# A change to a kernel

A Trainium2 kernel in Tile. Each change is traced through the code before it is run; then its result is given, and at the end why.

## The inputs

From the reference program:

~~~python
D_MODEL = 1024
BATCH = 1
SEQ = 512
DEPTH = 2
HEAD_DIM = 64
BLOCK = 128
A_HEADS = 8
A_KV_HEADS = 2
WINDOW = 128
B_HEADS = 8
FOX_BIAS_INIT = 3.0
C_HEADS = 8
IDX_HEADS = 4
IDX_DIM = 64
DSA_TOPK_MAX = 256
D_HEADS = 8
MLA_Q_RANK = 256
MLA_KV_RANK = 128
MLA_NOPE = 64
MLA_ROPE = 32
MLA_V = 64
ROPE_THETA = 10000.0
N_EXPERTS = 16
N_GROUPS = 4
EXPERTS_PER_GROUP = N_EXPERTS // N_GROUPS
TOPK_GROUPS = 1
TOPK_EXPERTS = 2
D_FF_EXPERT = 512
LN_EPS = 1e-5
RMS_EPS = 1e-6
ALPHA = (2 * DEPTH) ** 0.25
BETA = (8 * DEPTH) ** -0.25
N_EVEN = (DEPTH + 1) // 2
N_ODD = DEPTH // 2
MIX_WIDTH = A_HEADS * HEAD_DIM + B_HEADS * HEAD_DIM
EVEN_SIZES = (A_HEADS * HEAD_DIM, A_KV_HEADS * HEAD_DIM, A_KV_HEADS * HEAD_DIM,
              B_HEADS * HEAD_DIM, B_HEADS * HEAD_DIM, B_HEADS * HEAD_DIM, B_HEADS)
EVEN_VALUE_SLOTS = (2, 5)
ODD_VALUE_SLOTS = (2,)
kernel_name = 'hybrid_swa_fox_dsa_mla_grouped_moe_deepnorm'
_drawn_inputs = setup_inputs
def setup_inputs(seed: int = 0) -> dict:
    key = jax.random.key(seed)
    ks = jax.random.split(key, 20)
    nrm = lambda k, shape, scale: jax.random.normal(k, shape, jnp.float32) * scale
    even_in, odd_in = sum(EVEN_SIZES), sum(ODD_SIZES)
    ukv_scale = jnp.tile(jnp.concatenate([jnp.ones((MLA_NOPE,), jnp.float32),
                                          jnp.full((MLA_V,), BETA, jnp.float32)]), D_HEADS)
    return {
        'x': nrm(ks[0], (BATCH, SEQ, D_MODEL), 1.0),
        'even_w_in': nrm(ks[1], (N_EVEN, D_MODEL, even_in), D_MODEL ** -0.5) * _col_scale(EVEN_SIZES, EVEN_VALUE_SLOTS),
        'even_b_f': FOX_BIAS_INIT + nrm(ks[2], (N_EVEN, B_HEADS), 0.1),
        'even_sinks': nrm(ks[3], (N_EVEN, A_HEADS), 1.0),
        'odd_w_in': nrm(ks[4], (N_ODD, D_MODEL, odd_in), D_MODEL ** -0.5) * _col_scale(ODD_SIZES, ODD_VALUE_SLOTS),
        'odd_q_norm': 1.0 + nrm(ks[5], (N_ODD, MLA_Q_RANK), 0.02),
        'odd_kv_norm': 1.0 + nrm(ks[6], (N_ODD, MLA_KV_RANK), 0.02),
        'odd_w_uq': nrm(ks[7], (N_ODD, MLA_Q_RANK, D_HEADS * (MLA_NOPE + MLA_ROPE)), MLA_Q_RANK ** -0.5),
        'odd_w_ukv': nrm(ks[8], (N_ODD, MLA_KV_RANK, D_HEADS * (MLA_NOPE + MLA_V)), MLA_KV_RANK ** -0.5) * ukv_scale,
        'w_o': nrm(ks[9], (DEPTH, MIX_WIDTH, D_MODEL), MIX_WIDTH ** -0.5 * BETA),
        'ln_g': 1.0 + nrm(ks[10], (DEPTH, 2, D_MODEL), 0.02),
        'ln_b': nrm(ks[11], (DEPTH, 2, D_MODEL), 0.02),
        'router_w': nrm(ks[12], (D_MODEL, N_EXPERTS), D_MODEL ** -0.5),
        'router_b': nrm(ks[13], (N_EXPERTS,), 0.01),
        'moe_w_gate': nrm(ks[14], (DEPTH, N_EXPERTS, D_MODEL, D_FF_EXPERT), D_MODEL ** -0.5),
        'moe_w_up': nrm(ks[15], (DEPTH, N_EXPERTS, D_MODEL, D_FF_EXPERT), D_MODEL ** -0.5 * BETA),
        'moe_w_down': nrm(ks[16], (DEPTH, N_EXPERTS, D_FF_EXPERT, D_MODEL), D_FF_EXPERT ** -0.5 * BETA),
    }
def setup_inputs(seed=0):
    import zlib
    import numpy as np
    out = dict(_drawn_inputs(seed))
    spreads = {}
    factors = {'even_b_f': 56.952,
     'even_sinks': 5.367,
     'odd_q_norm': 8.0,
     'odd_kv_norm': 8.0,
     'odd_w_uq': 2.9}
    for name, (base, spread) in spreads.items():
        noise = np.random.default_rng([zlib.crc32(name.encode()), seed]).standard_normal(out[name].shape)
        drawn = base * np.exp(spread * noise) if base else spread * noise
        out[name] = jnp.asarray(drawn.astype(out[name].dtype))
    for name, factor in factors.items():
        out[name] = (out[name] * factor).astype(out[name].dtype)
    return out
~~~

## The kernel

This version passes the check below. Parts that the changes do not touch are left out, as marked.

~~~python
from contextlib import ExitStack
import numpy as np
import concourse.bass as bass
import concourse.tile as tile
from concourse import mybir
from concourse._compat import with_exitstack
F32 = mybir.dt.float32
F32R = mybir.dt.float32r
F16 = mybir.dt.float16
BF16 = mybir.dt.bfloat16
I32 = mybir.dt.int32
U32 = mybir.dt.uint32
AF = mybir.ActivationFunctionType
ALU = mybir.AluOpType
AX = mybir.AxisListType
PSUM = bass.MemoryType.PSUM
DRAM = bass.MemoryType.DRAM
D = 1024
S = 512
NT = 4
KD = 8
HD = 64
NE = 16
FF = 512
ALPHA = 4.0 ** 0.25
LN_EPS = 1e-5
RMS_EPS = 1e-6
NEG = -1.0e30
TAKEN = -3.0e38
CAP = 96
PSB = (2, 3, 2, 1)
W2 = 9
RING = 6
NRM = "D"
EVD = ""
LSP = "w"
LNT = "GHHV"
SGB = 2
OOB = 2048.0
def rope_tables():
    half = 16
    inv = np.float32(10000.0) ** (-np.arange(half, dtype=np.float32) / np.float32(half))
    ang = np.arange(S, dtype=np.float32)[:, None] * inv[None, :].astype(np.float32)
    return np.ascontiguousarray(
        np.concatenate([np.cos(ang), np.sin(ang)], axis=1).astype(np.float32))
@with_exitstack
def trunk_kernel(ctx: ExitStack, tc, x_in, even_w_in, even_b_f, even_sinks, odd_w_in,
                 odd_q_norm, odd_kv_norm, odd_w_uq, odd_w_ukv, w_o, ln_g, ln_b, router_w,
                 router_b, moe_w_gate, moe_w_up, moe_w_down, rope_cs, out, dbg=None):
    nc = tc.nc
    X1Q = nc.gpsimd
    V, A, G, T = nc.vector, nc.scalar, nc.gpsimd, nc.tensor
    dbg = dbg or {}
    def dump(name, ap):
        if name in dbg:
            nc.gpsimd.dma_start(dbg[name], ap)
    const = ctx.enter_context(tc.tile_pool(name="const", bufs=1))
    dram = ctx.enter_context(tc.tile_pool(name="dram", bufs=1, space=DRAM))
    ps = ctx.enter_context(tc.tile_pool(name="ps", bufs=1, space=PSUM))
    hl = ctx.enter_context(tc.tile_pool(name="hl", bufs=4))
    wp = ctx.enter_context(tc.tile_pool(name="wp", bufs=3))
    sm = ctx.enter_context(tc.tile_pool(name="sm", bufs=2))
    xo = ctx.enter_context(tc.tile_pool(name="xo", bufs=1))
    class Rows:
        def __init__(self, tag, dt=F32R):
            self.t = [xo.tile([128, 4, S], dt, name=f"{tag}{j}", tag=f"{tag}{j}") for j in range(2)]
        def __getitem__(self, k):
            return self.t[k // 4][:, k % 4, :]
    def ps_a():
        return ps.tile([128, 512], F32, name="ps_a", tag="a", bufs=PSB[0])
    def ps_s():
        return ps.tile([128, 512], F32, name="ps_s", tag="s", bufs=PSB[1])
    def ps_o():
        return ps.tile([128, 512], F32, name="ps_o", tag="o", bufs=PSB[3])
    def ps_t():
        return ps.tile([128, 512], F32, name="ps_t", tag="t", bufs=PSB[2])
    ndist = const.tile([128, 512], F32, name="ndist")
    G.iota(ndist, pattern=[[1, 512]], base=-384, channel_multiplier=-1, allow_small_or_imprecise_dtypes=True)
    jp = ndist[:, 384:512]
    ident = const.tile([128, 128], F32, name="ident")
    V.tensor_scalar(ident, jp, 0.0, None, op0=ALU.is_equal)
    tri = const.tile([128, 128], F32, name="tri")
    V.tensor_scalar(tri, jp, 0.0, None, op0=ALU.is_ge)
    tri16 = const.tile([128, 128], F16, name="tri16")
    V.tensor_scalar(tri16, jp, 0.0, None, op0=ALU.is_gt)
    ones = const.tile([128, 128], F32, name="ones")
    V.memset(ones, 1.0)
    ones16 = const.tile([128, 128], F16, name="ones16")
    V.memset(ones16, 1.0)
    cm = const.tile([128, 512], F32, name="cm")
    V.memset(cm[:, 0:384], 0.0)
    V.tensor_scalar(cm[:, 384:512], jp, 0.0, NEG, op0=ALU.is_gt, op1=ALU.mult)
    trib = const.tile([128, 128], BF16, name="trib")
    V.tensor_scalar(trib, jp, 0.0, NEG, op0=ALU.is_gt, op1=ALU.mult)
    idb = const.tile([128, 128], BF16, name="idb")
    V.tensor_scalar(idb, jp, 0.0, None, op0=ALU.is_equal)
    wbias = const.tile([128, 256], F32, name="wbias")
    V.tensor_scalar(wbias[:, 0:128], jp, 0.0, NEG, op0=ALU.is_le, op1=ALU.mult)
    V.tensor_copy(wbias[:, 128:256], cm[:, 384:512])
    V.tensor_tensor(out=wbias, in0=wbias, in1=ndist[:, 256:512], op=ALU.add)
    nslope = const.tile([128, 8], F32, name="nslope")
    islope = const.tile([128, 8], F32, name="islope")
    for h in range(8):
        V.memset(nslope[:, h:h + 1], -(2.0 ** -(h + 1)))
        V.memset(islope[:, h:h + 1], 2.0 ** (h + 1))
    slot1 = const.tile([128, CAP], F16, name="slot1")
    G.iota(slot1, pattern=[[1, CAP]], base=1, channel_multiplier=0, allow_small_or_imprecise_dtypes=True)
    io16 = const.tile([128, 16], F32, name="io16")
    G.iota(io16, pattern=[[1, 16]], base=0, channel_multiplier=0, allow_small_or_imprecise_dtypes=True)
    desc4 = const.tile([128, 4], F32, name="desc4")
    G.iota(desc4, pattern=[[-1, 4]], base=4, channel_multiplier=0, allow_small_or_imprecise_dtypes=True)
    recc = const.tile([128, NT, 2], F16, name="recc")
    G.iota(recc, pattern=[[128, NT], [0, 2]], base=-2048, channel_multiplier=1, allow_small_or_imprecise_dtypes=True)
    rw = const.tile([128, KD, NE], F32, name="rw")
    nc.sync.dma_start(rw, router_w.rearrange("(k p) e -> p k e", p=128))
    def bcast(dst, src, eng=None):
        (eng or nc.gpsimd).dma_start(dst, src.partition_broadcast(128))
    rb = const.tile([128, NE], F32, name="rb")
    bcast(rb, router_b)
    hold = [None]
    def wload(pieces, a, b):
        t = wp.tile([128, 2048], F32, name="wraw", tag="w")
        v = t[:, :a * b].rearrange("p (a b) -> p a b", a=a)
        for dst, src in pieces(v):
            if hold[0]:
                with tc.issue_after(hold[0].ins):
                    nc.sync.dma_start(dst, src)
            else:
                nc.sync.dma_start(dst, src)
        return v
    def unit(w, eng=V):
        a, n = w.shape[1], int(np.prod(w.shape[1:]))
        h = hl.tile([128, 1024], F32R, name="wh", tag="H")[:, :n].rearrange("p (a b) -> p a b", a=a)
        l = hl.tile([128, 1024], F32R, name="wl", tag="L")[:, :n].rearrange("p (a b) -> p a b", a=a)
        hv, lv = h, l
        if len(w.shape) == 4:
            hv, lv = (t.rearrange("p a (b c) -> p a b c", b=w.shape[2]) for t in (h, l))
        A.copy(hv, w)
        eng.tensor_tensor(out=lv, in0=w, in1=hv.bitcast(F32), op=ALU.subtract)
        return h, l
    def ksplit(w, n, eng=V):
        rows = []
        for u in range(w.shape[1] // n):
            h, l = unit(w[:, u * n:(u + 1) * n, :], eng)
            rows += [(h[:, j, :], l[:, j, :]) for j in range(n)]
        return rows
    def mm3(o, lh, ll, rh, rl, first, last):
        T.matmul(o, lh, rh, start=first, stop=False)
        T.matmul(o, lh, rl, start=False, stop=False)
        T.matmul(o, ll, rh, start=False, stop=last)
    def split_to(hdst, ldst, src):
        A.copy(hdst, src)
        V.tensor_tensor(out=ldst, in0=src, in1=hdst.bitcast(F32), op=ALU.subtract)
    def rsqrt(var, eps, n):
        v = sm.tile([128, n], F32, name="rs_v", tag=f"rs_v{n}")
        V.tensor_scalar(v, var, eps, None, op0=ALU.add)
        h = sm.tile([128, n], F32, name="rs_h", tag=f"rs_h{n}")
        V.tensor_scalar(h, v, -0.5, None, op0=ALU.mult)
        q = sm.tile([128, n], I32, name="rs_q", tag=f"rs_q{n}")
        V.tensor_scalar(q, v.bitcast(I32), -0.5, float(0x5F3759DF), op0=ALU.mult, op1=ALU.add)
        r = q.bitcast(F32)
        for _ in range(3):
            c = sm.tile([128, n], F32, name="rs_c", tag=f"rs_c{n}")
            if n == 1:
                V.scalar_tensor_tensor(out=c, in0=r, scalar=h, in1=r, op0=ALU.mult, op1=ALU.mult)
            else:
                V.tensor_tensor(out=c, in0=r, in1=r, op=ALU.mult)
                V.tensor_tensor(out=c, in0=c, in1=h, op=ALU.mult)
            r2 = sm.tile([128, n], F32, name="rs_r", tag=f"rs_r{n}", bufs=8)
            V.scalar_tensor_tensor(out=r2, in0=c, scalar=1.5, in1=r, op0=ALU.add, op1=ALU.mult)
            r = r2
        return r
    evac_n = [0]
    def evac(dst, src, act=None):
        evac_n[0] += 1
        if act if act is not None else evac_n[0] % 2:
            A.copy(dst, src)
        else:
            V.tensor_copy(dst, src)
    def ln_stats(sts):
        n = len(sts)
        mv = sm.tile([128, n, 2], F32, name="mv", tag=f"mv{n}")
        for j, st in enumerate(sts):
            V.bn_aggr(mv[:, j, :], st)
        return mv, rsqrt(mv[:, :, 1], LN_EPS, n)
    def ln_apply(y, mu, rs, gb, bb):
        V.scalar_tensor_tensor(out=y, in0=y, scalar=mu, in1=gb, op0=ALU.subtract, op1=ALU.mult)
        V.scalar_tensor_tensor(out=y, in0=y, scalar=rs, in1=bb, op0=ALU.mult, op1=ALU.add)
    def minus(mu, rs):
        nm = sm.tile([128, 1], F32, name="nmr", bufs=4)
        V.scalar_tensor_tensor(out=nm, in0=mu, scalar=-1.0, in1=rs, op0=ALU.mult, op1=ALU.mult)
        return nm
    def ln_apply_pool(y, mu, rs, gb, bb):
        A.activation(out=y, in_=y, func=AF.Identity, scale=rs, bias=minus(mu, rs))
        G.tensor_tensor(out=y, in0=y, in1=gb, op=ALU.mult)
        G.tensor_tensor(out=y, in0=y, in1=bb, op=ALU.add)
    xr = [const.tile([128, D], F32, name=f"xr{i}") for i in range(NT)]
    def transpose_x(i, XH, XL):
        for c in range(2):
            p = ps_t()
            for k in range(4):
                T.transpose(p[:, k * 128:(k + 1) * 128], xr[i][:, (c * 4 + k) * 128:(c * 4 + k + 1) * 128], ident)
            pv = p.rearrange("p (k t) -> p k t", k=4)
            split_to(XH.t[c][:, :, i * 128:(i + 1) * 128], XL.t[c][:, :, i * 128:(i + 1) * 128], pv)
    def proj_t(w, XH, XL, eng=V):
        h, l = unit(w, eng)
        o = ps_a()
        for k in range(KD):
            mm3(o, h[:, k, :], l[:, k, :], XH[k], XL[k], k == 0, k == KD - 1)
        return o
    def proj_n(rows, XH, XL, i, n):
        o = ps_a()
        for k in range(KD):
            mm3(o[:, :n], XH[k][:, i * 128:(i + 1) * 128], XL[k][:, i * 128:(i + 1) * 128],
                rows[k][0], rows[k][1], k == 0, k == KD - 1)
        return o
    HALF = (slice(0, 64), slice(64, 128))
    def copy_pool(dst, src):
        if src.dtype != F32:
            src = src.bitcast(F32)
        return G.tensor_scalar(dst, src, 1.0, 1.0, op0=ALU.mult, op1=ALU.mult)
    def stack_q(o, scales, dst):
        for h in range(2):
            a, b = HALF[h], HALF[1 - h]
            A.activation(out=dst[h][a], in_=o[a], func=AF.Copy, scale=scales[h])
            V.scalar_tensor_tensor(out=dst[h][b], in0=o[a], scalar=scales[h], in1=dst[h][a].bitcast(F32),
                                   op0=ALU.mult, op1=ALU.subtract)
    def stack_k(o, dup, low):
        for h in range(2):
            a, b = HALF[h], HALF[1 - h]
            A.copy(dup[h][a], o[a])
            ins = copy_pool(dup[h][b], dup[h][a])
            V.tensor_tensor(out=low[a], in0=o[a], in1=dup[h][a].bitcast(F32), op=ALU.subtract)
        return ins
    def logits(Sp, h, q, dup, low, more=False):
        T.matmul(Sp, q, dup, start=True, stop=False)
        T.matmul(Sp, q[HALF[h]], low[HALF[h]], start=False, stop=not more)
    def pair(n, get):
        if 2 * n <= 512:
            t = get()
            return [t[:, 0:n], t[:, n:2 * n]], [t[:, 0:2 * n]]
        v = [get()[:, 0:n] for _ in range(2)]
        return v, v
    def softmax(work, Sp, n, bias=None, slopes=None, sink=None, norm=V):
        pt, _ = pair(n, lambda: work.tile([128, 512], F32, name="p", tag="p"))
        mx = sm.tile([128, 2], F32, name="mx", bufs=4)
        sums = sm.tile([128, 2], F32, name="sums", bufs=4)
# ... lines 248 to 254 left out
        nm = sm.tile([128, 2], F32, name="nm", bufs=4)
# ... lines 256 to 259 left out
        if sink:
            es = sm.tile([128, 2], F32, name="es", bufs=4)
# ... lines 262 to 268 left out
        ri = sm.tile([128, 2], F32, name="ri", bufs=4)
# ... lines 270 to 273 left out
    def pv(work, pt, nb, O, i, vcols, br):
# ... lines 275 to 279 left out
        pT, pTa = pair(n, lambda: work.tile([128, 512], F32, name="pT", tag="pT", bufs=3))
# ... lines 281 to 289 left out
    def causal(S_, nb):
        T.matmul(S_[:, (nb - 1) * 128:nb * 128], idb, trib, start=False, stop=True)
    aff = const.tile([128, NT, NE], F32, name="aff")
    O = const.tile([128, NT, 2, NE], F16, name="O")
    M = const.tile([128, NT, NE], F16, name="M")
    gates = const.tile([128, NT, 2], F32, name="gates")
    idx = const.tile([128, NE], U32, name="idx")
    gslot = const.tile([128, NE], F32, name="gslot")
    def router_fold(l):
        gbT = const.tile([128, 2, KD], F32, name="gbT", tag="gbT")
        for j, src in enumerate((ln_g[l, 0], ln_b[l, 0])):
            nc.gpsimd.dma_start(gbT[:, j, :].unsqueeze(2), src.rearrange("(k p a) -> p k a", p=128, a=1))
        rwgb = const.tile([128, 2, KD, NE], F32, name="rwgb", tag="rwgb")
# ... lines 303 to 306 left out
        sc = const.tile([128, 2, NE], F32, name="rsc", tag="rsc")
# ... lines 308 to 312 left out
    def choose(u, t0, t1):
# ... lines 314 to 316 left out
        sel = sm.tile([128, NT, NE], F32, name="sel", bufs=1)[:, 0:n]
        V.tensor_tensor(out=sel, in0=aff[:, ts_], in1=rb.unsqueeze(1).to_broadcast([128, n, NE]), op=ALU.add)
        sg = sel.rearrange("p t (g j) -> p (t g) j", j=4)
        pr = sm.tile([128, 16, 6], F32, name="pr", bufs=1)[:, 0:4 * n]
# ... lines 321 to 324 left out
        gs = sm.tile([128, NT, 4], F32, name="gs")[:, 0:n]
        V.tensor_reduce(out=gs.rearrange("p t g -> p (t g)"), in_=pr, axis=AX.X, op=ALU.max)
        gm = sm.tile([128, NT], F32, name="gm")[:, 0:n]
# ... lines 328 to 330 left out
        gm2 = sm.tile([128, NT], F32, name="gm2")[:, 0:n]
# ... lines 332 to 335 left out
        m8 = sm.tile([128, NT, 8], F32, name="rm8", bufs=1)
        i8 = sm.tile([128, NT, 8], U32, name="ri8", bufs=1)
# ... lines 338 to 341 left out
        f8 = sm.tile([128, NT, 2], F32, name="rf8")[:, 0:n]
# ... lines 343 to 346 left out
    def weights():
        t = sm.tile([128, NT, 2, NE], F32, name="gt", tag="gt", bufs=1)
        V.tensor_tensor(out=t, in0=O, in1=aff.unsqueeze(2).to_broadcast([128, NT, 2, NE]), op=ALU.mult)
        a2 = sm.tile([128, NT, 2], F32, name="a2")
        V.tensor_reduce(out=a2, in_=t, axis=AX.X, op=ALU.add)
        as_ = sm.tile([128, NT], F32, name="as_")
        V.tensor_tensor(out=as_, in0=a2[:, :, 0], in1=a2[:, :, 1], op=ALU.add)
        V.reciprocal(as_, as_)
        V.tensor_tensor(out=gates, in0=a2, in1=as_.unsqueeze(2).to_broadcast([128, NT, 2]), op=ALU.mult)
    def slots(sl, oh0, t0, t1):
        pp = ps_s()
        n = t1 - t0
        T.matmul(pp[:, 0:n * NE], tri16, M[:, t0:t1].rearrange("p t e -> p (t e)"), start=True, stop=(t1 == 1))
        for j in range(1, t1):
            a = max(t0, j)
            T.matmul(pp[:, (a - t0) * NE:n * NE], ones16, M[:, a - j:t1 - j].rearrange("p t e -> p (t e)"),
                     start=False, stop=(j == t1 - 1))
        V.scalar_tensor_tensor(out=sl[:, t0:t1], in0=pp[:, 0:n * NE].rearrange("p (t e) -> p t e", e=NE), scalar=1.0,
                               in1=M[:, t0:t1], op0=ALU.add, op1=ALU.mult)
        return V.tensor_tensor(out=oh0[:, t0:t1], in0=slot1.unsqueeze(1).to_broadcast([128, n, CAP]),
                               in1=sl[:, t0:t1, 0:1].to_broadcast([128, n, CAP]), op=ALU.is_equal)
    def first_rows(ps2, oh0, t0, t1):
        for c in range(2):
            if t0 == 0:
                T.matmul(ps2[c][:, 0:4 * CAP], idb, cm[:, 0:2 * CAP].bitcast(BF16), start=True, stop=False)
            for k in range(4):
                for i in range(t0, t1):
                    T.matmul(ps2[c][:, k * CAP:(k + 1) * CAP], xr[i][:, (c * 4 + k) * 128:(c * 4 + k + 1) * 128],
                             oh0[:, i, :], start=False, stop=(i == NT - 1 and k == 3))
    def after_slots(sl, oht, flag):
        Of = O.rearrange("p t c e -> p (t c) e")
        R = sm.tile([128, NT * 2, NE], F16, name="R", bufs=1)
        V.tensor_tensor(out=R, in0=Of, in1=recc.rearrange("p t c -> p (t c)").unsqueeze(2).to_broadcast([128, 8, NE]), op=ALU.mult)
        t = sm.tile([128, NT, 2, NE], F32, name="pt", tag="gt", bufs=1)
        V.tensor_tensor(out=t, in0=O, in1=sl.unsqueeze(2).to_broadcast([128, NT, 2, NE]), op=ALU.mult)
        pos = sm.tile([128, NT * 2], F32, name="pos")
        V.tensor_reduce(out=pos, in_=t.rearrange("p t c e -> p (t c) e"), axis=AX.X, op=ALU.add)
        sp = ps_s()
        for j in range(NT * 2):
            oh = sm.tile([128, CAP], F16, name="oh", bufs=4)
# ... lines 387 to 390 left out
        for i in range(NT):
            eq = sm.tile([128, CAP], F32, name="eq")
# ... lines 393 to 400 left out
        og = sm.tile([128, NT * 2, NE], F32, name="og", tag="gt", bufs=1)
# ... lines 402 to 404 left out
        for j in range(NT * 2):
            eq = sm.tile([128, CAP], F32, name="eq")
# ... lines 407 to 409 left out
    def half_proj(chunk, oH, oL, g, i):
        o = ps_a()
        for k in range(4):
            ts_ = slice(i * 128, (i + 1) * 128)
            mm3(o, oH[4 * g + k][:, ts_], oL[4 * g + k][:, ts_], *chunk[k], k == 0, k == 3)
        return o
    def out_proj0(chunk_src, oH, oL, g):
        for c in range(2):
            rows = ksplit(wload(chunk_src(c, g), 4, 512), 2, G if "w" in LSP else V)
            for i in range(NT):
                ys = xr[i][:, c * 512:(c + 1) * 512]
                V.scalar_tensor_tensor(out=ys, in0=ys, scalar=ALPHA, in1=half_proj(rows, oH, oL, g, i),
                                       op0=ALU.mult, op1=ALU.add)
    def out_proj(l, chunk_src, oH, oL, g, x1d, work, main):
        lnt = wp.tile([128, 2, D], F32, name="lnt", tag="w")
# ... lines 425 to 427 left out
        sts = [sm.tile([128, 2, 6], F32, name="st", tag="st", bufs=6) for _ in range(NT)]
        if main:
            rwg, rsc = router_fold(l)
            u = sm.tile([128, NT, NE], F32, name="u", bufs=1)
            lgs = ps_s()[:, 0:2 * NT * NE].rearrange("p (c t e) -> p c t e", c=2, t=NT)
            sl = sm.tile([128, NT, NE], F32, name="sl", bufs=1)
            oh0 = work.tile([128, NT, CAP], F32, name="oh0")
        rows = [ksplit(wload(chunk_src(c, g), 4, 512), 2) for c in range(2)]
        def tile_y(i):
            for c in range(2):
# ... lines 438 to 440 left out
                if main:
# ... lines 442 to 444 left out
                    yT = work.tile([128, 512], F32, name="yT", tag="sg", bufs=2)
# ... lines 446 to 449 left out
        def tile_ln(i):
            mv, rs = ln_stats(sts[i:i + 1])
            if main:
                V.scalar_tensor_tensor(out=u[:, i, :], in0=lgs[:, 0, i, :], scalar=rs, in1=rsc, op0=ALU.mult, op1=ALU.add)
                V.scalar_tensor_tensor(out=u[:, i, :], in0=lgs[:, 1, i, :], scalar=rs, in1=u[:, i, :], op0=ALU.mult, op1=ALU.add)
            ln_apply_pool(xr[i], mv[:, 0, 0:1], rs, gb, bb)
            X1Q.dma_start(x1d[i * 128:(i + 1) * 128, :], xr[i])
# ... lines 457 to 473 left out
    def clear(yd, after):
        yv = yd.rearrange("(p r) d -> p (r d)", p=128).rearrange("p (a b) -> p a b", b=256)
        with tc.issue_after(after.ins):
            for a in range(0, 16, 8):
                nc.gpsimd.dma_start(yv[:, a:a + 8, :], cm[:, 0:256].unsqueeze(1).to_broadcast([128, 8, 256]))
    def even_mixer(yd):
        w = even_w_in[0].rearrange("(k p) c -> p k c", p=128)
        wo = w_o[0]
        with tc.tile_pool(name="ev", bufs=1) as ev, tc.tile_pool(name="evw", bufs=4) as work:
            XH = Rows("XH")
            XL = Rows("XL")
            sink = ev.tile([128, 8], F32, name="sink")
            bcast(sink, even_sinks[0])
            sinks = ev.tile([128, 8], F32, name="sinks")
            V.tensor_tensor(out=sinks, in0=sink, in1=islope, op=ALU.mult)
            bf = ev.tile([128, 8], F32, name="bf")
            bcast(bf, even_b_f[0])
            vt = ev.tile([128, NT, 640], F32, name="vt")
            z = ev.tile([128, NT, 8], F32, name="z")
            oR = ev.tile([128, 6, S], F32, name="oR")
            def q_tiles():
                return ev.tile([128, 4, S], F32R, name="qs", tag="qs", bufs=2)
            def k_tiles():
                t = ev.tile([128, 6, S], F32R, name="ks", tag="ks", bufs=2)
                return t[:, 0:4, :], t[:, 4:6, :]
            def cols(c0, n):
                return lambda v: [(v, w[:, :, c0:c0 + n])]
            def q_a(g):
                W = wload(lambda v: [(v[:, :, 0:128], w[:, :, g * 128:g * 128 + 128]),
# ... lines 503 to 513 left out
            def k_b(g):
                W = wload(cols(1280 + g * 256, 256), 8, 256)
                dup, low = k_tiles()
                for b in range(2):
                    stack_k(proj_t(W[:, :, b * 128:(b + 1) * 128], XH, XL), [dup[:, 2 * b + a, :] for a in range(2)],
                            low[:, b, :])
                return dup, low
            def q_b(g):
                W = wload(cols(768 + g * 256, 256), 8, 256)
                qs = q_tiles()
                for b in range(2):
                    stack_q(proj_t(W[:, :, b * 128:(b + 1) * 128], XH, XL), [0.125] * 2,
                            [qs[:, 2 * b + a, :] for a in range(2)])
                return qs
            def values(n, trans=False):
                rows = []
                for kh in range(2):
                    ks = slice(kh * 4, kh * 4 + 4)
                    if n == 0:
                        W = wload(lambda v: [(v[:, :, 0:128], w[:, ks, 640:768]),
                                             (v[:, :, 128:324], w[:, ks, 1792:1988])], 4, 324)
                    else:
                        W = wload(lambda v: [(v, w[:, ks, 1988:2312])], 4, 324)
# ... lines 537 to 548 left out
            def attn_a(b, qs):
                O = ps_o()
# ... lines 551 to 563 left out
            cc = ev.tile([128, NT, 8], F32, name="cc")
            cd = dram.tile([32, 128], F32, name="cd")
            def forget():
                az = ev.tile([128, 32], F32, name="az")
# ... lines 568 to 571 left out
                lf = ev.tile([128, NT, 8], F32, name="lf")
# ... lines 573 to 582 left out
                cts = ev.tile([32, 128], F32, name="cts")
                V.tensor_scalar(cts, ct[0:32, 0:128], -1.0, None, op0=ALU.mult)
                nc.gpsimd.dma_start(cd, cts)
            def attn_b(b, qs, ks, dst):
                ncb = []
                for h in range(2):
                    t = work.tile([128, S], F32, name="ncb", tag="ncb", bufs=2)
# ... lines 590 to 592 left out
                O = ps_o()
# ... lines 594 to 623 left out
            def wo_src(c, g):
                cs = slice(c * 512, c * 512 + 512)
                if g == 0:
                    return lambda v: [(v[0:64], wo[0:256, cs].rearrange("(k p) c -> p k c", p=64)),
                                      (v[64:128], wo[256:512, cs].rearrange("(k p) c -> p k c", p=64))]
                return lambda v: [(v, wo[512:1024, cs].rearrange("(k p) c -> p k c", p=128))]
# ... lines 630 to 637 left out
    def odd_mixer(yd=None):
        w = odd_w_in[0].rearrange("(k p) c -> p k c", p=128)
        wo = w_o[1]
        with tc.tile_pool(name="od", bufs=1) as od, tc.tile_pool(name="odw", bufs=4) as work:
            XH = Rows("XH")
            XL = Rows("XL")
            for i in range(NT):
                transpose_x(i, XH, XL)
            cst = od.tile([128, NT, 32], F32, name="cst")
            nc.gpsimd.dma_start(cst, rope_cs.rearrange("(t p) c -> p t c", p=128))
            qg = od.tile([128, 256], F32, name="qg")
            bcast(qg, odd_q_norm[0])
            kg = od.tile([128, 128], F32, name="kg")
            bcast(kg, odd_kv_norm[0])
            def rope(dst, x, i, nh, scl, tg):
                cb = cst[:, i, 0:16].unsqueeze(1).to_broadcast([128, nh, 16])
                sb = cst[:, i, 16:32].unsqueeze(1).to_broadcast([128, nh, 16])
                x1, x2 = x[:, :, 0:16], x[:, :, 16:32]
                t = [work.tile([128, nh, 16], F32, name=f"rp{tg}{j}", tag=f"rp{tg}{j}", bufs=1) for j in range(4)]
                for j, (a_, b_) in enumerate(((x1, cb), (x2, sb), (x1, sb), (x2, cb))):
                    V.scalar_tensor_tensor(out=t[j], in0=a_, scalar=scl, in1=b_, op0=ALU.mult, op1=ALU.mult)
                V.tensor_tensor(out=dst[:, :, 0:16], in0=t[0], in1=t[1], op=ALU.subtract)
                V.tensor_tensor(out=dst[:, :, 16:32], in0=t[2], in1=t[3], op=ALU.add)
# ... lines 661 to 665 left out
            vc = od.tile([128, NT, 64], F32, name="vc")
            wi = od.tile([128, NT, 4], F32, name="wi")
            dk = od.tile([96, 8, S], F32, name="dk")
            latq = [hl.tile([128, 1024], F32R, name="latq", tag=t).rearrange("p (k t) -> p k t", k=2) for t in ("H", "L")]
            latk = [hl.tile([128, 1024], F32R, name="latk", tag=t)[:, 0:512] for t in ("H", "L")]
            for i in range(NT):
# ... lines 672 to 674 left out
                sq = work.tile([128, S], F32, name="sq", tag="pT", bufs=3)
                ss = sm.tile([128, 2], F32, name="ss")
                A.activation(out=sq[:, 0:256], in_=o[:, 68:324], func=AF.Square, scale=256.0 ** -0.5, accum_out=ss[:, 0:1])
                A.activation(out=sq[:, 256:384], in_=o[:, 324:452], func=AF.Square, scale=128.0 ** -0.5, accum_out=ss[:, 1:2])
                rr = rsqrt(ss, RMS_EPS, 2)
                lat = work.tile([128, 512], F32, name="lat", tag="p")
                V.scalar_tensor_tensor(out=lat[:, 0:256], in0=o[:, 68:324], scalar=rr[:, 0:1], in1=qg,
                                       op0=ALU.mult, op1=ALU.mult)
                V.scalar_tensor_tensor(out=lat[:, 256:384], in0=o[:, 324:452], scalar=rr[:, 1:2], in1=kg,
                                       op0=ALU.mult, op1=ALU.mult)
                rope(lat[:, 384:416].unsqueeze(1), o[:, 452:484].unsqueeze(1), i, 1, 1.0, "k")
                p = ps_t()
                for j in range(3):
                    T.transpose(p[:, j * 128:(j + 1) * 128], lat[:, j * 128:(j + 1) * 128], ident)
                T.transpose(p[0:96, 384:512], lat[:, 320:416], ident)
                pvw = p.rearrange("p (k t) -> p k t", k=4)
                ts_ = slice(i * 128, (i + 1) * 128)
                split_to(latq[0][:, :, ts_], latq[1][:, :, ts_], pvw[:, 0:2, :])
                split_to(latk[0][:, ts_], latk[1][:, ts_], pvw[:, 2, :])
                A.copy(dk[64:96, 0, ts_], pvw[64:96, 3, :])
            rep_ = copy_pool(dk[64:96, 1:8, :], dk[64:96, 0:1, :].to_broadcast([32, 7, S]))
            if yd is not None:
                clear(yd, rep_)
            kc = od.tile([128, 2, S], F32R, name="kc")
            ki = od.tile([128, 2, S], F32R, name="ki", tag="ki")
            o = proj_t(wload(lambda v: [(v[:, :, 0:64], w[:, :, 512:576]), (v[:, :, 64:128], w[:, :, 896:960])], 8, 128), XH, XL)
            for h, t in enumerate((kc, ki)):
                a, b = HALF[h], HALF[1 - h]
                split_to(t[a, 0, :], t[a, 1, :], o[a])
                copy_pool(t[b], t[a])
            W = wload(lambda v: [(v, w[:, :, 640:896])], 8, 256)
            def q_tiles():
                return od.tile([128, 4, S], F32R, name="qs", tag="qs", bufs=2)
            qi = q_tiles()
            for b in range(2):
                stack_q(proj_t(W[:, :, b * 128:(b + 1) * 128], XH, XL), [1.0] * 2, [qi[:, 2 * b + h, :] for h in range(2)])
            score = {}
            for i in range(1, NT):
                n = (i + 1) * 128
                s_ = od.tile([128, n], F32, name=f"sc{i}")
                score[i] = s_
                for b in range(2):
                    Sp = [ps_s()[:, 0:n] for _ in range(2)]
                    for h in range(2):
                        logits(Sp[h], h, qi[:, 2 * b + h, i * 128:(i + 1) * 128], ki[:, 0, :n], ki[:, 1, :n])
                    for h in range(2):
                        rl = work.tile([128, S], F32, name="rl", tag="p")
                        A.activation(out=rl[:, :n], in_=Sp[h], func=AF.Relu, scale=0.125)
                        V.scalar_tensor_tensor(out=s_, in0=rl[:, :n], scalar=wi[:, i, 2 * b + h:2 * b + h + 1],
                                               in1=(cm[:, 512 - n:512] if 2 * b + h == 0 else s_),
                                               op0=ALU.mult, op1=ALU.add)
            sc = 96.0 ** -0.5
            rows = ksplit(wload(lambda v: [(v, odd_w_uq[0].rearrange("(k p) c -> p k c", p=128))], 2, 768), 1)
            dq = od.tile([96, 8, S], F32, name="dq")
            for i in range(NT):
                ts_ = slice(i * 128, (i + 1) * 128)
                for c in range(2):
                    cs = slice(c * 384, (c + 1) * 384)
                    o = ps_a()
                    for k in range(2):
                        mm3(o[:, :384], latq[0][:, k, ts_], latq[1][:, k, ts_], rows[k][0][:, cs], rows[k][1][:, cs],
                            k == 0, k == 1)
                    ov = o[:, :384].rearrange("p (h d) -> p h d", h=4)
                    qn = work.tile([128, 512], F32, name="qn", tag="p")[:, 0:384].rearrange("p (h d) -> p h d", h=4)
                    A.activation(out=qn[:, :, 0:64], in_=ov[:, :, 0:64], func=AF.Copy, scale=sc)
                    rope(qn[:, :, 64:96], ov[:, :, 64:96], i, 4, sc, "q")
                    p = ps_t()[0:96, :].rearrange("p (h t) -> p h t", h=4)
                    for h in range(4):
                        T.transpose(p[:, h, :], qn[:, h, :], ident)
                    A.copy(dq[:, 4 * c:4 * c + 4, ts_], p)
            W = wload(lambda v: [(v[:, 0, :], odd_w_ukv[0])], 1, 1024)
            Wv = W[:, 0, :].rearrange("p (h a c) -> p a h c", h=8, a=2)
            vd = od.tile([128, 4, S], F32, name="vd")
            uk = [t.rearrange("p h c -> p (h c)") for t in unit(Wv[:, 0])]
            uv = [t.rearrange("p h c -> p (h c)") for t in unit(Wv[:, 1])]
            for b in range(4):
                o = ps_a()
                bs = slice(b * 128, (b + 1) * 128)
                mm3(o, uk[0][:, bs], uk[1][:, bs], latk[0], latk[1], True, True)
                for h in range(2):
                    A.copy(dk[0:64, 2 * b + h, :], o[HALF[h]])
            for i in range(NT):
                o = ps_a()
                ts_ = slice(i * 128, (i + 1) * 128)
                mm3(o, latk[0][:, ts_], latk[1][:, ts_], uv[0], uv[1], True, True)
                A.copy(vd[:, i, :], o)
            def top_keys(i, rounds):
                for _ in range(rounds):
                    m8 = sm.tile([128, 8], F32, name="m8", tag=f"m8{i}")
                    V.max(m8, score[i])
                    V.match_replace(score[i], m8, score[i], TAKEN)
            def key_bias(i):
                V.tensor_scalar(score[i], score[i], TAKEN, NEG, op0=ALU.not_equal, op1=ALU.mult)
                n = (i + 1) * 128
                V.tensor_tensor(out=score[i], in0=score[i], in1=ndist[:, 512 - n:512], op=ALU.add)
            qc = {}
            def q_c(g):
                W = wload(lambda v: [(v, w[:, :, g * 256:(g + 1) * 256])], 8, 256)
                qc[g] = q_tiles()
                for b in range(2):
                    stack_q(proj_t(W[:, :, b * 128:(b + 1) * 128], XH, XL, G if "q" in LSP else V),
                            [0.125 * 2.0 ** (4 * g + 2 * b + a + 1) for a in range(2)],
                            [qc[g][:, 2 * b + a, :] for a in range(2)])
            def attn_d(b, dst):
                O = ps_o()
                for i in range(NT):
                    nb = i + 1
                    n = nb * 128
                    qs = slice(i * 128, (i + 1) * 128)
                    Sp = [ps_s()[:, 0:n] for _ in range(2)]
                    for h in range(2):
                        T.matmul(Sp[h], dq[:, 2 * b + h, qs], dk[:, 2 * b + h, :n], start=True, stop=False)
                        causal(Sp[h], nb)
                    pt = softmax(work, Sp, n, norm=G if "D" in NRM else V)
                    pv(work, pt, nb, O, i, lambda j, h: vd[:, j, (2 * b + h) * 64:(2 * b + h) * 64 + 64], "D")
                dst(O)
            def attn_c(b):
                O = ps_o()
                for i in range(NT):
                    nb = i + 1
                    n = nb * 128
                    Sp = [ps_s()[:, 0:n] for _ in range(2)]
                    for h in range(2):
                        logits(Sp[h], h, qc[b // 2][:, 2 * (b % 2) + h, i * 128:(i + 1) * 128], kc[:, 0, :n], kc[:, 1, :n])
                    pt = softmax(work, Sp, n, [score[i] if i else wbias[:, 128:256]] * 2,
                                 ([2.0 ** -(2 * b + 1), 2.0 ** -(2 * b + 2)], nslope[:, 2 * b:2 * b + 2]), norm=G if "C" in NRM else V)
                    pv(work, pt, nb, O, i, lambda j, h: vc[:, j, :], "C")
                split_to(oH[b], oL[b], O)
            oR = od.tile([128, 2, S], F32, name="oR", tag="ki")
            attn_d(0, lambda O: A.copy(oR[:, 0, :], O))
            q_c(0)
            attn_d(1, lambda O: A.copy(oR[:, 1, :], O))
            q_c(1)
            oH = Rows("XH")
            oL = Rows("XL")
            def wo_src(c, g):
                return lambda v: [(v, wo[g * 512:(g + 1) * 512, c * 512:(c + 1) * 512].rearrange("(k p) c -> p k c", p=128))]
            for b in range(2, 4):
                attn_d(b, lambda O: split_to(oH[4 + b], oL[4 + b], O))
            for b in range(2):
                split_to(oH[4 + b], oL[4 + b], oR[:, b, :])
            for rnd in range(16):
                for i in range(1, NT):
                    top_keys(i, 1)
            for i in range(1, NT):
                key_bias(i)
            for b in range(2):
                attn_c(b)
            out_proj0(wo_src, oH, oL, 1)
            for b in range(2, 4):
                attn_c(b)
            return wo_src, oH, oL, 0
    def moe(l, mo, sl, ps2, routed, x1d, yd, flag, finish):
        nload = [0]
        xg_of = {}
        def spare(nm):
            return mo.tile([128, 2048], F32, name=nm, tag="sp", bufs=W2 - RING)
        def wload2(pieces, a, b):
            n = nload[0]
            nload[0] += 1
            if n < W2 - RING:
                t = spare("wraw4")
            elif W2 <= n < W2 + 3:
                t = wp.tile([128, 2048], F32, name="wraw", tag="w")
            elif n == W2 + 3:
                t = xo.tile([128, 2048], F32, name="wraw3", tag="XH1")
            else:
                t = mo.tile([128, 2048], F32, name="wraw2", tag="w2", bufs=RING)
            v = t.rearrange("p (a b) -> p a b", a=a)
            for dst, src in pieces(v):
                hold[0] = nc.sync.dma_start(dst, src)
            return v
        m1 = xo.tile([128, 2, D], F32, name="m1", tag="XH0")
        m2 = xo.tile([128, 2, D], F32R, name="m2", tag="XL0")
        m3 = xo.tile([128, 2, D], F32, name="m3", tag="XL1")
        xgs, yos = [m1[:CAP, j, :] for j in range(2)], [m3[:CAP, j, :] for j in range(2)]
        gH, gL = (m2[:, j, 0:KD * CAP].rearrange("p (k t) -> p k t", k=KD) for j in range(2))
        sts = [sm.tile([128, 2, 6], F32, name="st", tag="st", bufs=6) for _ in range(NT)]
        def gather(e):
            if len(xgs) == 2 and nload[0] > W2 + 3:
                m4 = xo.tile([128, 2, D], F32, name="m4", tag="XH1")
                xgs.extend(m4[:CAP, j, :] for j in range(2))
            xg_of[e] = xgs.pop(0)
            G.indirect_dma_start(out=xg_of[e], out_offset=None, in_=x1d[:, :],
                                 in_offset=bass.IndirectOffsetOnAxis(ap=idx[:CAP, e:e + 1], axis=0),
                                 bounds_check=S - 1, oob_is_err=False)
        def rows_in(e):
            xg = xg_of.pop(e)
            xgs.append(xg)
            for c in range(2):
                p = ps_t()
                for k in range(4):
                    T.transpose(p[:, k * CAP:(k + 1) * CAP], xg[:, (c * 4 + k) * 128:(c * 4 + k + 1) * 128],
                                ident[:CAP, :CAP])
                put_rows(c, p)
        def put_rows(c, p):
            split_to(gH[:, c * 4:c * 4 + 4, :].rearrange("p k t -> p (k t)"),
                     gL[:, c * 4:c * 4 + 4, :].rearrange("p k t -> p (k t)"), p[:, 0:4 * CAP])
        def up(e, wsrc):
            o = ps_s()
            wv = wsrc[l, e].rearrange("(k p) f -> p k f", p=128)
            for c in range(2):
                rows = ksplit(wload2(lambda v: [(v, wv[:, c * 4:c * 4 + 4, :])], 4, 512), 2)
                for k in range(4):
                    mm3(o[:CAP], gH[:, c * 4 + k, :], gL[:, c * 4 + k, :], rows[k][0], rows[k][1],
                        c == 0 and k == 0, c == 1 and k == 3)
            return o
        def act(g, u):
            sg = mo.tile([128, FF], F32, name="sg", tag="sg", bufs=SGB)[:CAP]
            A.activation(out=sg, in_=g[:CAP], func=AF.Silu)
            V.tensor_tensor(out=sg, in0=sg, in1=u[:CAP], op=ALU.mult)
            return sg
        def hidden(sg):
            p = ps_t()
            for k in range(4):
                T.transpose(p[:, k * CAP:(k + 1) * CAP], sg[:, k * 128:(k + 1) * 128], ident[:CAP, :CAP])
            hH = mo.tile([128, 4, CAP], F32R, name="hH", tag="hH")
            hL = mo.tile([128, 4, CAP], F32R, name="hL", tag="hL")
            split_to(hH.rearrange("p k t -> p (k t)"), hL.rearrange("p k t -> p (k t)"), p[:, 0:4 * CAP])
            return hH, hL
        def down_load(e):
            dv = moe_w_down[l, e].rearrange("(k p) d -> p k d", p=128)
            return [wload2(lambda v: [(v, dv[:, :, c * 512:(c + 1) * 512])], 4, 512) for c in range(2)]
        def down(raw, hH, hL):
            for c in range(2):
                cs = slice(c * 512, (c + 1) * 512)
                rows = ksplit(raw[c], 2)
                o = ps_a()
                for k in range(4):
                    mm3(o[:CAP], hH[:, k, :], hL[:, k, :], rows[k][0], rows[k][1], k == 0, k == 3)
                yield c, cs, o
        def scatter(e, hH, hL):
            for c, cs, o in down(down_load(e), hH, hL):
                A.activation(out=yos[e % 2][:, cs], in_=o[:CAP], func=AF.Copy, scale=gslot[:CAP, e:e + 1])
            G.indirect_dma_start(out=yd[:, :], out_offset=bass.IndirectOffsetOnAxis(ap=idx[:CAP, e:e + 1], axis=0),
                                 in_=yos[e % 2], in_offset=None, bounds_check=S - 1, oob_is_err=False, compute_op=ALU.add)
        last = NE - 1
        queue = list(range(3, NE))
        sg = h = None
        for c in range(2):
            put_rows(c, ps2[c])
        oht = mo.tile([CAP, S], F32R, name="oht")
        after_slots(sl, oht, flag)
        for e in (1, 2):
            gather(e)
        for e in range(NE):
            g = up(e, moe_w_gate)
            if sg:
                h = hidden(sg)
            if e == last:
                scatter(e - 1, *h)
            u = up(e, moe_w_up)
            sg = act(g, u)
            if e < last:
                rows_in(e + 1)
                while xgs and len(queue):
                    gather(queue.pop(0))
                if h:
                    scatter(e - 1, *h)
        raw = down_load(last)
        lnt = spare("lnt").rearrange("p (c d) -> p c d", c=2)
        gb, bb = lnt[:, 0, :], lnt[:, 1, :]
        bcast(gb, ln_g[l, 1])
        bcast(bb, ln_b[l, 1])
        for i in range(0, NT, 2):
            yy = spare("yy").rearrange("p (c d) -> p c d", c=2)
            nc.sync.dma_start(yy, yd.rearrange("(a c p) d -> a p c d", c=2, p=128)[i // 2])
            for c in range(2):
                V.scalar_tensor_tensor(out=xr[i + c], in0=xr[i + c], scalar=ALPHA, in1=yy[:, c, :], op0=ALU.mult, op1=ALU.add)
        halves = []
        gl = gslot[:CAP, last:last + 1]
        for c, cs, o in down(raw, *hidden(sg)):
            yH, yL = (m2[:CAP, j, cs] for j in range(2))
            A.activation(out=yH, in_=o[:CAP], func=AF.Copy, scale=gl)
            V.scalar_tensor_tensor(out=yL, in0=o[:CAP], scalar=gl, in1=yH.bitcast(F32), op0=ALU.mult, op1=ALU.subtract)
            halves.append((yH, yL))
        for i in range(NT):
            for c in range(2):
                cs = slice(c * 512, (c + 1) * 512)
                q = ps_s()
                for j in range(2):
                    T.matmul(q, oht[:, i * 128:(i + 1) * 128], halves[c][j], start=(j == 0), stop=(j == 1))
                V.tensor_tensor(out=xr[i][:, cs], in0=q, in1=xr[i][:, cs], op=ALU.add)
                V.bn_stats(sts[i][:, c, :], xr[i][:, cs])
            mv, rs = ln_stats(sts[i:i + 1])
            A.activation(out=xr[i], in_=xr[i], func=AF.Identity, scale=rs, bias=minus(mv[:, 0, 0:1], rs))
            for c in range(2):
                cs = slice(c * 512, (c + 1) * 512)
                x = xr[i][:, cs]
                m, a = {"G": (G, G), "V": (V, V), "M": (G, V), "H": ((G, G), (V, V))[c]}[LNT[i]]
                m.tensor_tensor(out=x, in0=x, in1=gb[:, cs], op=ALU.mult)
                a.tensor_tensor(out=x, in0=x, in1=bb[:, cs], op=ALU.add)
            finish(i)
    def dense_moe(l, finish):
        with tc.tile_pool(name="de", bufs=1) as de:
            gd = dram.tile([NE, S], F32, name=f"gd{l}")
            xt = Rows("XH", F32)
            lgs = de.tile([128, NT, NE], F32, name="dlg")
            for i in range(NT):
                for c in range(2):
                    p = ps_t()
                    for k in range(4):
                        T.transpose(p[:, k * 128:(k + 1) * 128],
                                    xr[i][:, (c * 4 + k) * 128:(c * 4 + k + 1) * 128], ident)
                    A.copy(xt.t[c][:, :, i * 128:(i + 1) * 128], p.rearrange("p (k t) -> p k t", k=4))
                lg = ps_t()
                for k in range(KD):
                    T.matmul(lg[:, 0:NE], xt[k][:, i * 128:(i + 1) * 128], rw[:, k, :], start=(k == 0), stop=(k == KD - 1))
                A.copy(lgs[:, i, :], lg[:, 0:NE])
                A.activation(out=xr[i], in_=xr[i], func=AF.Copy, scale=ALPHA)
            choose(lgs, 0, NT)
            weights()
            g2 = de.tile([128, NT, 2, NE], F32, name="dg2")
            V.tensor_tensor(out=g2, in0=O, in1=gates.unsqueeze(3).to_broadcast([128, NT, 2, NE]), op=ALU.mult)
            V.tensor_tensor(out=g2[:, :, 0, :], in0=g2[:, :, 0, :], in1=g2[:, :, 1, :], op=ALU.add)
            for i in range(NT):
                p = ps_t()
                T.transpose(p[0:NE, 0:128], g2[:, i, 0, :], ident)
                gt = de.tile([NE, 128], F32, name=f"dgt{i}")
                A.copy(gt, p[0:NE, 0:128])
                nc.sync.dma_start(gd[:, i * 128:(i + 1) * 128], gt)
            with tc.For_i(0, NE, 1) as e:
                wg = de.tile([128, KD, FF], F32, name="dwg")
                wu = de.tile([128, KD, FF], F32, name="dwu")
                wd = de.tile([128, 4, D], F32, name="dwd")
                ge = de.tile([128, NT], F32, name="dge")
# ... lines 1001 to 1005 left out
                hT = de.tile([128, 4, S], F32, name="dhT")
# ... lines 1007 to 1022 left out
            gb = de.tile([128, D], F32, name="dlng")
            bb = de.tile([128, D], F32, name="dlnb")
            bcast(gb, ln_g[l, 1])
            bcast(bb, ln_b[l, 1])
            for i in range(NT):
                st = sm.tile([128, 2, 6], F32, name="st", tag="st", bufs=6)
# ... lines 1029 to 1033 left out
    def write_out(i):
        nc.sync.dma_start(out[0, i * 128:(i + 1) * 128, :], xr[i])
    flags = const.tile([128, 2], F32, name="flags")
    def x_load(i):
        nc.sync.dma_start(xr[i], x_in[0, i * 128:(i + 1) * 128, :])
    x1d0 = dram.tile([S, D], F32, name="x1d0")
    x1d1 = dram.tile([S, D], F32, name="x1d1")
    yd0 = dram.tile([S, D], F32, name="yd0")
    yd1 = dram.tile([S, D], F32, name="yd1")
    def layer(l, mixer, x1d, yd, finish):
        proj = mixer(yd)
        with tc.tile_pool(name="mo", bufs=1) as mo:
            sl, ps2, routed = out_proj(l, *proj, x1d, mo, True)
            for i in range(NT):
                dump(f"x1_{l}_{i}", xr[i])
            moe(l, mo, sl, ps2, routed, x1d, yd, flags[:, l:l + 1], finish)
# ... lines 1050 to 1053 left out
    most = const.tile([128, 1], I32, name="most")
# ... lines 1055 to 1064 left out
_INS = ['x', 'even_w_in', 'even_b_f', 'even_sinks', 'odd_w_in', 'odd_q_norm', 'odd_kv_norm', 'odd_w_uq',
        'odd_w_ukv', 'w_o', 'ln_g', 'ln_b', 'router_w', 'router_b', 'moe_w_gate', 'moe_w_up', 'moe_w_down']
_OUTS = [((1, 512, 1024), 'float32')]
def kernel(**inputs):
# ... lines 1069 to 1074 left out
    for name, a in given.items():
        arrays[f"in_{name}_dram"] = a
        args.append(nc.dram_tensor(f"in_{name}_dram", a.shape, mybir.dt.from_np(a.dtype), kind="ExternalInput").ap())
    for i, (shape, dtype) in enumerate(_OUTS):
        dt = mybir.dt.from_np(np.dtype(dtype))
        args.append(nc.dram_tensor(f"out_{i}_dram", shape, dt, kind="ExternalOutput").ap())
# ... lines 1081 to 1086 left out
~~~

## The check

Each version is built for the chip and then run in the instruction-level simulator with its race detector on. The run must end, and the outputs must be finite and agree with the reference within bounds. A version can fail by a data race, a semaphore race, a deadlock, NaN or inf, wrong values, a read of memory that it has not written, or a refusal by the build. The simulator fills memory that was never written with NaN and refuses most reads of bytes that still belong to an earlier tile. Tile gives a tile its slot at its first write; tiles of one tag take their slots in the order in which the code first writes them, while other ready work may be reordered; a deadlock over slots is found when the kernel is built. The race detector takes semaphore waits and drains, with what follows from them, as order. Queue order serves between TensorE's matmuls and transposes, except in the row-tile case below; on another engine it does not order a compute instruction's write after an earlier compute instruction's read, whatever the distance. It also counts as data races, when nothing orders them, two engines on one PSUM bank and 32-partition quadrant, reads included; two matmuls from different row tiles of one tiling mode into one bank and quadrant; and two Pool instructions in which different Q7 cores both read or both write the same 16 partitions, the cores being counted from each operand's start partition. A wait on an engine's compute instruction covers its earlier compute instructions. Most reads of SBUF or PSUM bytes last written under another tensor's name are refused, padding included.

## Change 1, to the kernel above

~~~diff
--- before.py
+++ after.py
@@ -31,6 +31,7 @@
 PSB = (2, 3, 2, 1)
 W2 = 9
 RING = 6
+RNDS = (3, 0)
 NRM = "D"
 EVD = ""
 LSP = "w"
@@ -57,7 +58,7 @@
     const = ctx.enter_context(tc.tile_pool(name="const", bufs=1))
     dram = ctx.enter_context(tc.tile_pool(name="dram", bufs=1, space=DRAM))
     ps = ctx.enter_context(tc.tile_pool(name="ps", bufs=1, space=PSUM))
-    hl = ctx.enter_context(tc.tile_pool(name="hl", bufs=4))
+    hl = ctx.enter_context(tc.tile_pool(name="hl", bufs=3))
     wp = ctx.enter_context(tc.tile_pool(name="wp", bufs=3))
     sm = ctx.enter_context(tc.tile_pool(name="sm", bufs=2))
     xo = ctx.enter_context(tc.tile_pool(name="xo", bufs=1))
@@ -826,17 +827,20 @@
             return wo_src, oH, oL, 0
     def moe(l, mo, sl, ps2, routed, x1d, yd, flag, finish):
         nload = [0]
+        a, b = "s" * (W2 - RING), "w" * RING
+        slot_of = ((a + b + "ppp") * RNDS[0] + (a + b) * RNDS[1] + b * 16)
+        slot_of = slot_of[:W2 + 3] + "x" + slot_of[W2 + 3:]
         xg_of = {}
         def spare(nm):
             return mo.tile([128, 2048], F32, name=nm, tag="sp", bufs=W2 - RING)
         def wload2(pieces, a, b):
-            n = nload[0]
+            t = slot_of[nload[0]]
             nload[0] += 1
-            if n < W2 - RING:
+            if t == "s":
                 t = spare("wraw4")
-            elif W2 <= n < W2 + 3:
+            elif t == "p":
                 t = wp.tile([128, 2048], F32, name="wraw", tag="w")
-            elif n == W2 + 3:
+            elif t == "x":
                 t = xo.tile([128, 2048], F32, name="wraw3", tag="XH1")
             else:
                 t = mo.tile([128, 2048], F32, name="wraw2", tag="w2", bufs=RING)
~~~

### Trace

1. The diff, in order.
 - `RNDS = (3, 0)`: a new constant, used only in `moe`.
 - `hl` pool: `bufs=4` becomes `bufs=3`. It carries tags "H" and "L", each slot [128, 1024] of 4 bytes, 4 KiB per partition. Users are `unit` and `latq`/`latk` in `odd_mixer`.
 - `slot_of`: a new string in `moe` that decides the tag of each weight load.
 - `wload2`: `n` and its ranges are replaced by `t = slot_of[nload[0]]`, choosing among tags "sp", "w" (pool `wp`), "XH1" and "w2".

2. Is `slot_of` long enough and well formed? W2 = 9 and RING = 6, so `a` = "sss" and `b` = "wwwwww". `(a + b + "ppp") * 3` is 36 characters, `(a + b) * 0` adds none, and `b * 16` is 96. With the inserted "x" the length is 133. Loads per expert: gate 2, up 2, down 2; 16 experts make 96. The largest index is 95, so no IndexError. The parameters `a, b` of `wload2` shadow the outer strings, but `slot_of` is already built. The variable `t` holds a character first and is then rebound to a tile in every branch. Closed.

3. Does the slot sequence break an order? Indices 0-2 are s, 3-8 w, 9-11 p, 12 x, as before. Then 13-15 s, 16-21 w, 22-24 p, 25-27 s, 28-33 w, 34-36 p, and w from 37 to 95.
 - Tag "XH1": `wraw3` at index 12, then `m4` only when `nload[0] > W2 + 3`, so `m4` is written after `wraw3`. Same point as before the change.
 - Tag "sp" has 3 slots. Each `wraw4` is read by the `unit` that splits it and is then dead. The later `lnt` and two `yy` tiles follow index 27 by many experts.
 - Tag "w" in `wp` has 3 slots. Loads 22-24 and 34-36 are in experts 4 and 6; the next layer's `wload` calls come later.
 Each raw tile is filled by its own `hold[0] = nc.sync.dma_start(dst, src)` over all of its 2048 columns (4 x 512) before `unit` reads it. Nothing unwritten is read here.

4. Space: `hl` falls by one slot in each of two tags, 8 KiB per partition, and no pool grows. No overflow can arise from the change.

5. Now `bufs=3` for "H" and "L". How many tiles of one tag must live together? `proj_t` takes one unit at a time (8 x 128 = 1024) and frees it after its matmuls, so 3 slots serve.
 `out_proj0` takes a 4 x 512 weight with n = 2, two units, used over four `i`. The next `c` takes one more early, then waits for the first two, whose readers need nothing newer. That serves also.

6. `odd_mixer`, with real slots. `latq` takes one H and one L, and `latk` takes one H and one L. Both are filled in the loop `for i in range(NT)` by `split_to(latq[0]...)` and `split_to(latk[0]...)`. Readers of `latq` are `mm3(o[:, :384], latq[0][:, k, ts_], ...)` in the query loop. Readers of `latk` are the `uk` and `uv` loops further down. So after the first loop two H slots of three are held, and one is left.
 The next units, for `kc`/`ki` and the two blocks of `qi`, rotate through the third slot one at a time, since each `proj_t` finishes on its own. No block there.

7. Then `rows = ksplit(wload(...odd_w_uq...), 2, 768), 1)`. The width is w.shape[1] = 2 and n = 1, so two units of 768 columns each: rows[0] and rows[1], each with one H and one L tile. rows[0] takes the third H slot after the last `qi` unit. Where does rows[1] get its H slot? Three tiles could release one:
 - `latq` H: its last reader is the query loop at i = 3, c = 1, k = 1, which reads rows[1].
 - `latk` H: its readers use `uk` and `uv`, made by `unit(Wv[:, 0])` and `unit(Wv[:, 1])`. Those tiles have tag "H" and are first written after rows[1], by the tag order.
 - rows[0] H: its last reader is i = 3, c = 1, k = 0. Could that matmul run ahead of rows[1]? Each trip takes `o = ps_a()`, and PSB[0] = 2. Trip (0,0) writes k = 0 with rows[0] in bank A and then needs rows[1] for k = 1; trip (0,1) does likewise in bank B. Trip (1,0) needs a bank that only a completed and evacuated `o` returns. So i = 3 is never reached.
 All three releases lead back to rows[1]. The A.copy in `unit` that would first write rows[1] waits for ever. Tag "L" has the same four tiles and the same cycle.
 With four slots, latq + latk + rows[0] + rows[1] is exactly four, and the old code fits.

8. Could reordering by the scheduler break the cycle? Reordering helps only where work is ready. The `uk` units cannot overtake rows[1] in their tag, and no fourth slot exists. The dependencies are data dependencies and slot counts, so no schedule avoids them.

9. A second place, reached earlier, in `out_proj`: `rows = [ksplit(wload(chunk_src(c, g), 4, 512), 2) for c in range(2)]`. This is 2 units for each of 2 chunks, four H tiles, read by `tile_y(i)` whose loop is `for c in range(2)`. Its body (lines 438 to 440) is left out. If it calls `half_proj(rows[c], ...)` per tile, the fourth unit waits for unit 0 to be released by i = 3, while (0, c=1) and (1, c=1) sit in both `ps_a` banks needing the fourth unit: the same kind of stall. `values` and the odd input rows are left out also. The verdict does not need them, because step 7 rests on printed lines.

10. Do the other kinds of failure come first? No wait was removed, no engine or operand type changed, and the tile order within "sp", "XH1" and "w2" stays consistent. A slot cycle is detected while the kernel is built, before any value is computed, so races or wrong values cannot be reached.

11. Weighing: the load schedule in `moe` closes clean (133 entries for 96 loads, XH1 order kept). The cut of `hl` to three slots is certain to be too small in `odd_mixer`, where four H and four L tiles must be live together, and probably in `out_proj` before it. The forecast is a deadlock over slots, found during the build.

Verdict before the run: it deadlocks (chance of passing: 4 in 100).

### Result

The version deadlocked.

~~~text
DeadlockException: Deadlock detected!
Tile wh_183 (needed by I-185, InstTensorCopy from kernel.py::139) is waiting for a slot of tag 'H' of pool 'hl' (bufs=3); all of that tag's slots are held by wh_168, wh_172, wh_179.
Tile rwgb_8089 (needed by I-8090, InstTensorTensor from kernel.py::305) is waiting for a slot of tag 'rwgb' (without tag= or offset=, a tile's tag is its name) of pool 'const' (bufs=1); all of that tag's slots are held by rwgb_2262.
Tile wraw_592 (needed by I-593, InstDMACopy from kernel.py::130) is waiting for a slot of tag 'w' of pool 'wp' (bufs=3); all of that tag's slots are held by wraw_176, wraw_351, wraw_388.
Tile ps_a_284 (needed by I-285, InstMatmult from kernel.py::149) is waiting for a slot of tag 'a' of pool 'ps' (bufs=2); all of that tag's slots are held by ps_a_202, ps_a_243.
If the tiles on a line above must be live at the same time, raise bufs= for their tag or give some of them another tag.
  line 1085, in kernel: with tile.TileContext(nc) as tc:
~~~

## Trying a fix

Step 7 found the fault: `hl` with `bufs=3` is too small. The message shows an earlier stall on tag 'H': wh_183 waits behind wh_168, wh_172 and wh_179, and ps_a_284 behind two held banks, likely in `values`. The repair tried here supplies a fourth slot to both tags.

~~~diff
--- before.py
+++ after.py
@@ -59,5 +59,5 @@
     dram = ctx.enter_context(tc.tile_pool(name="dram", bufs=1, space=DRAM))
     ps = ctx.enter_context(tc.tile_pool(name="ps", bufs=1, space=PSUM))
-    hl = ctx.enter_context(tc.tile_pool(name="hl", bufs=3))
+    hl = ctx.enter_context(tc.tile_pool(name="hl", bufs=4))
     wp = ctx.enter_context(tc.tile_pool(name="wp", bufs=3))
     sm = ctx.enter_context(tc.tile_pool(name="sm", bufs=2))
~~~

Four slots hold `latq`, `latk` and both query units, and every earlier user has the count with which the kernel passed. The pool takes back 8 KiB per partition, and the load schedule adds no slots, so the space total equals the old one. The remaining risk is the new order of tags "sp", "w" and "w2" in `moe`, which the first stall hid. Its 133 entries cover 96 loads, and each raw tile dies after its split, so the risk is small. Chance of passing: 93 in 100.

The patched version passed the check.

The patch cures the fault: the patched version passed, so four slots in tags "H" and "L" suffice, and the new load order in `moe` runs with them. It was not run on a chip. It gives up the cut of `hl` and its 8 KiB per partition; `slot_of` and `RNDS` stay. That the stall stood in `values` is a guess at left-out lines, which the pass does not settle.

## Why change 1 failed

The rule, from the slot message: tiles of one tag that must be live at the same time need that many slots. Before the change, `bufs=4` gave exactly the four that `latq`, `latk` and the two `odd_w_uq` units need together, and it also served the earlier place where the build stopped.

On a chip. The build stops while the instructions are being ordered, so no program exists and nothing reaches a chip.

The trace in hindsight. The forecast was right. Step 7 decided it: fewer "H" slots than tiles that must live together, with only two `ps_a` banks. Its place in `odd_mixer` counts four tiles correctly, but the build's first stuck tile comes earlier, likely in `values`. The `odd_mixer` cycle was not run on its own; the patched version, with four slots, has no such fault. Step 9 named `values` and `out_proj` but rested on left-out lines; whether `out_proj` stalls with three slots stays not run. Step 2 holds: 36 + 96 + 1 = 133 entries for 96 loads, and the patched version passed with `slot_of` kept.

To carry over. When a change lowers `bufs` of a shared pool, count for each tag the tiles that one consumer loop needs at once, including lists gathered over several loads and long-lived tiles in the same tag.
